# A change to a kernel

A Trainium2 kernel in raw Bass. Each change is traced through the code before it is run; then its result is given, and at the end why.

## The inputs

From the reference program:

~~~python
D_MODEL = 1024
BATCH = 1
SEQ = 1024
DEPTH = 1
N_HEADS = 8
HEAD_DIM = 64
ATTN_WIDTH = N_HEADS * HEAD_DIM
IDX_HEADS = 8
IDX_DIM = 64
INDEX_TOPK_MAX = 256
CONV_WIDTH = 512
CONV_GROUPS = 8
CONV_K = 3
N_BRANCHES = 2
D_FF = 2816
FFN_CONV_K = 3
Q_BLOCK = 64
EPS = 1e-6
kernel_name = "hybrid_gated_dsa_shortconv_convffn"
SPLIT_SIZES = (
    ATTN_WIDTH,
    ATTN_WIDTH,
    ATTN_WIDTH,
    IDX_HEADS * IDX_DIM,
    IDX_DIM,
    IDX_HEADS,
    CONV_WIDTH,
    CONV_WIDTH,
    CONV_WIDTH,
    N_BRANCHES * D_MODEL,
)
IN_COLS = sum(SPLIT_SIZES)
_drawn_inputs = setup_inputs
def setup_inputs(seed: int = 0) -> dict:
    key = jax.random.key(seed)
    ks = jax.random.split(key, 16)
    f32 = jnp.float32
    def nrm(k, shape, scale):
        return jax.random.normal(k, shape, f32) * scale
    return {
        "x": jax.random.normal(ks[0], (BATCH, SEQ, D_MODEL), f32),
        "norm_mix_g": 1.0 + nrm(ks[1], (DEPTH, D_MODEL), 0.02),
        "w_in": nrm(ks[2], (DEPTH, D_MODEL, IN_COLS), D_MODEL ** -0.5),
        "b_gate": nrm(ks[3], (DEPTH, N_BRANCHES * D_MODEL), 0.02),
        "w_attn_out": nrm(ks[4], (DEPTH, ATTN_WIDTH, D_MODEL), ATTN_WIDTH ** -0.5),
        "conv_w": nrm(ks[5], (DEPTH, CONV_K, CONV_WIDTH), CONV_K ** -0.5),
        "w_conv_out": nrm(ks[6], (DEPTH, CONV_WIDTH, D_MODEL), CONV_WIDTH ** -0.5),
        "w_o": nrm(ks[7], (DEPTH, D_MODEL, D_MODEL), D_MODEL ** -0.5),
        "norm_ffn_g": 1.0 + nrm(ks[8], (DEPTH, D_MODEL), 0.02),
        "w_up": nrm(ks[9], (DEPTH, D_MODEL, 2 * D_FF), D_MODEL ** -0.5),
        "ffn_conv_w": nrm(ks[10], (DEPTH, FFN_CONV_K, 2 * D_FF), FFN_CONV_K ** -0.5),
        "w_down": nrm(ks[11], (DEPTH, D_FF, D_MODEL), D_FF ** -0.5),
        "norm_final_g": 1.0 + nrm(ks[12], (D_MODEL,), 0.02),
    }
def setup_inputs(seed=0):
    import zlib
    import numpy as np
    out = dict(_drawn_inputs(seed))
    spreads = {}
    factors = {'b_gate': 8.0, 'norm_ffn_g': 4.434, 'norm_final_g': 2.894}
    for name, (base, spread) in spreads.items():
        noise = np.random.default_rng([zlib.crc32(name.encode()), seed]).standard_normal(out[name].shape)
        drawn = base * np.exp(spread * noise) if base else spread * noise
        out[name] = __import__('jax').numpy.asarray(drawn.astype(out[name].dtype))
    for name, factor in factors.items():
        out[name] = (out[name] * factor).astype(out[name].dtype)
    return out
~~~

## The kernel

This version passes the check below. Parts that the changes do not touch are left out, as marked.

~~~python
from contextlib import ExitStack, contextmanager
import numpy as np
import concourse.bass as bass
from concourse import mybir
P = 128
D = 1024
S = 1024
DT = D // P
ST = S // P
NH = 8
HD = 64
PT_ = NH * HD // P
CW = 512
CT = CW // P
FF = 2816
FT = FF // P
TOPK = 256
EPS = 1e-6
HALF = 512
Q0, K0, V0 = 0, 512, 1024
IQ0, IK0, IW0 = 1536, 2048, 2112
CH0, CB0, CC0, G0 = 2120, 2632, 3144, 3656
PAIRS = ST * PT_
C_IKW = 0
C_IQ = 1
C_CONV = 5
C_GROUP = 17
C_Q = 29
C_K = 33
C_V = 37
C_GA = 41
C_AO = 49
C_WO = 53
C_FF = 61
N_CHUNKS = 127
T_GMIX, T_GFFN, T_GFIN, T_BIAS = 0, 8, 16, 24
T_CONV = 40
T_FCONV = T_CONV + 3 * CT
N_CONST = T_FCONV + 3 * 2 * FT
TAKEN = -3e38
ACAUSAL = -1e38
UNCHOSEN = -2e38
MASKED = -1e30
def mask_at(t):
    return P * t * (t + 1) // 2
def wide(w):
    return w // PT_ >= 4
def s_names(w):
    return [("s", w, 0), ("s", w, 1)] if wide(w) else [("s", w)]
def pt_names(w):
    return [("pt", w, 0), ("pt", w, 1)] if wide(w) else [("pt", w, 0)]
def tickets():
    order = ["n0_sum", "n0_bc", "ikw", *[("iq", p) for p in range(PT_)], "iw_tok"]
    order += [("dots", t, h) for t in range(2, ST) for h in range(NH)]
    order += [("conv", n) for n in range(3 * CT)]
    for j in range(4):
        order += [("gc", 2 * j), ("gc", 2 * j + 1), ("co", 2 * j), ("co", 2 * j + 1)]
    order += [("q", p) for p in range(PT_)] + [("k", p) for p in range(PT_)]
    order += [("v", 0)]
    for p in range(1, PT_):
        order += [("v", p), ("vt", p - 1)]
    order += [("ga", 0), ("vt", PT_ - 1)] + [("ga", e) for e in range(1, DT)]
    order += s_names(0) + s_names(1)
    for w in range(PAIRS + 1):
        if w < PAIRS:
            order += pt_names(w)
        if w + 2 < PAIRS:
            order += s_names(w + 2)
        if w >= 1:
            order += [("o", w - 1)]
    order += [("ao", e) for e in range(DT)] + [("wo", e) for e in range(DT)]
    order += ["n1_sum", "n1_bc"]
    order += [("up", 0, m) for m in range(4)]
    for g in range(1, FT // 2):
        order += [("up", g, m) for m in range(4)] + [("dn", g - 1, e) for e in range(DT)]
    order += [("dn", FT // 2 - 1, e) for e in range(DT)]
    order += ["n2_sum", "n2_bc"]
    return {name: n for n, name in enumerate(order)}
def build(nc, xT, wts, consts, outT, bc_dram, ga_dram):
    f32, f32r = mybir.dt.float32, mybir.dt.float32r
    ALU, ACT = mybir.AluOpType, mybir.ActivationFunctionType
    ds = bass.ds
    U = tickets()
    scale = float(HD) ** -0.5
    iw_scale = float(NH) ** -0.5 * float(HD) ** -0.5
    KB = 1024
    base = 16512
    X = base
    Q = X + 64 * KB
    M = Q + 80 * KB
    W = M + 18 * KB
    G = W + 28 * KB
    Z = G + 8 * KB
    def at(name, shape, dt, where):
        return nc.alloc_sbuf_tensor_at(name, [P, *shape], dt, offset=where)
# ... lines 96 to 100 left out
    ident = at("ident", [P], f32, Z + 1024)
    ones = at("ones", [P], f32, Z + 1536)
    small = at("small", [64], f32, Z + 2048)
    iw_tok = at("iw_tok", [ST, NH], f32, Z + 2304)
    att_small = at("att_small", [4, 4], f32, Z + 2560)
    top8 = at("top8", [8], f32, Z + 2624)
    xn_hi = at("xn_hi", [DT, S], f32r, X)
    xn_lo = at("xn_lo", [DT, S], f32r, X + 32 * KB)
    x_in = at("x_in", [DT, S], f32, Q)
# ... lines 110 to 122 left out
    q_raw = at("q_raw", [PT_, S], f32, Q)
    k_hi = at("k_hi", [PT_, S], f32r, Q + 16 * KB)
    k_lo = at("k_lo", [PT_, S], f32r, Q + 32 * KB)
    v_hi = at("v_hi", [ST, NH * HD], f32r, Q + 48 * KB)
    v_lo = at("v_lo", [ST, NH * HD], f32r, Q + 64 * KB)
    mask = at("mask", [ST * (ST + 1) // 2 * P], f32, M)
    probs = at("probs", [2, 2, S], f32, X)
    qs_hi = at("qs_hi", [2, PT_, P], f32r, X + 16 * KB)
    qs_lo = at("qs_lo", [2, PT_, P], f32r, X + 20 * KB)
    pt_hi = at("pt_hi", [2, ST, 2 * P], f32r, X + 32 * KB)
    pt_lo = at("pt_lo", [2, ST, 2 * P], f32r, X + 48 * KB)
    at_hi = at("at_hi", [PT_, S], f32r, X + 32 * KB)
    at_lo = at("at_lo", [PT_, S], f32r, X + 48 * KB)
    gate_in = at("gate_in", [2, 2, S], f32, M)
# ... lines 137 to 145 left out
    with ctx:
        pair = [ctx.enter_context(nc.psum_tensor(f"pair{i}", [P, S], f32)) for i in range(4)]
        def sem(name):
            return ctx.enter_context(nc.semaphore(name))
# ... lines 150 to 153 left out
        out_ready = sem("out_ready")
# ... lines 155 to 167 left out
        ga_stored = [sem("ga_stored0"), sem("ga_stored1")]
        k_staged, k_lo_done, v_staged, v_lo_done = sem("k_staged"), sem("k_lo_done"), sem("v_staged"), sem("v_lo_done")
        qs_hi_done, qs_lo_done = sem("qs_hi_done"), sem("qs_lo_done")
        exp_done, recip_done, probs_done = sem("exp_done"), sem("recip_done"), sem("probs_done")
        pt_hi_done, at_hi_done, at_lo_done = sem("pt_hi_done"), sem("at_hi_done"), sem("at_lo_done")
        gate_loaded = [sem("gate_loaded0"), sem("gate_loaded1")]
        merged, mg_hi_done, mg_lo_done = sem("merged"), sem("mg_hi_done"), sem("mg_lo_done")
# ... lines 175 to 178 left out
        block = ctx.enter_context(nc.Block())
        def wait_output(eng, name, more=0):
            eng.wait_ge(out_ready, U[name] + 1 + more)
        def wait_evacuated(eng, name, laps=0):
            eng.wait_ge(evacuated[U[name] % 4], U[name] // 4 + 1 + laps)
        def psum(name):
            return pair[U[name] % 4]
        def freed(name):
            return evacuated[U[name] % 4]
        def logits_of(w, a):
            n = (w // PT_ + 1) * P
            return (("s", w, a), slice(0, n)) if wide(w) else (("s", w), slice(a * HALF, a * HALF + n))
        last_of = [("ikw")] + [("iq", p) for p in range(PT_)] + [("conv", n) for n in range(12)]
        for j in range(4):
            last_of += [("gc", 2 * j), ("gc", 2 * j + 1), ("co", 2 * j + 1)]
        last_of += [("q", p) for p in range(4)] + [("k", p) for p in range(4)] + [("v", p) for p in range(4)]
# ... lines 195 to 201 left out
        def _(sp):
            def load_chunk(c, lap=None):
                if c >= 3:
                    sp.wait_ge(w_lo_done, c - 2 + (0 if lap is None else 12 * lap))
                src = wts[c] if lap is None else wts[ds(c + 12 * lap, 1)].rearrange("a p n -> p (a n)")
                sp.dma_start(w_raw[:, c % 3].rearrange("p a b -> p (a b)"), src).then_inc(w_loaded[c % 3], 16)
# ... lines 208 to 210 left out
            for c in range(C_AO + 5):
# ... lines 212 to 218 left out
                if 0 <= e < DT:
                    wait_evacuated(sp, ("ga", e))
                    sp.dma_start(ga_dram[e], stage[:, e % 2]).then_inc(ga_stored[e % 2], 16)
            wait_evacuated(sp, s_names(PAIRS - 1)[-1])
            for n in range(2):
                sp.wait_ge(bc_stored[n], 16 * DT // 2)
                sp.wait_ge(ga_stored[n], 16 * DT // 2)
            for e in range(DT):
                if e >= 2:
                    sp.wait_ge(merged, e - 1)
                sp.dma_start(gate_in[:, e % 2, 0], ga_dram[e]).then_inc(gate_loaded[e % 2], 16)
                sp.dma_start(gate_in[:, e % 2, 1], bc_dram[e]).then_inc(gate_loaded[e % 2], 16)
                if e == 1:
                    wait_evacuated(sp, ("o", PAIRS - 1))
                    for d in range(DT):
                        sp.dma_start(h[:, d], xT[d]).then_inc(x_loaded[d], 16)
            for c in range(C_AO + 5, C_FF + 6):
                load_chunk(c)
# ... lines 237 to 239 left out
            for d in range(DT):
                sp.wait_ge(out_scaled, d + 1)
                sp.dma_start(outT[d], nrm_x[:, d % 2]).then_inc(out_stored[d % 2], 16)
            for n in range(2):
                sp.wait_ge(out_stored[n], 16 * DT // 2)
        @block.tensor
        def _(pe):
            def take_pair(name, more=0, laps=0):
                if U[name] >= 4:
                    pe.wait_ge(evacuated[U[name] % 4], U[name] // 4 + laps)
            def three(out, w_h, w_l, x_h, x_l, first, last):
                nc.tensor.matmul(out, w_h, x_h, start=first, stop=False)
                nc.tensor.matmul(out, w_h, x_l, start=False, stop=False)
                return nc.tensor.matmul(out, w_l, x_h, start=False, stop=last)
            def product(name, slot, blocks, x_h, x_l, each_k=None):
                for half in range(2):
                    cols = slice(half * HALF, (half + 1) * HALF)
                    for n, b in enumerate(blocks):
                        if each_k is not None and half == 0:
                            each_k(n)
                        last = three(psum(name)[:, cols], w_hi[:, slot, b], w_lo[:, slot, b],
                                     x_h(n)[:, cols], x_l(n)[:, cols], n == 0, n == len(blocks) - 1)
                last.then_inc(out_ready, 1)
            def chunk(c, names, x_h, x_l, each_k=None, lap=None, laps_psum=0):
                pe.wait_ge(w_lo_done, c + 1 + (0 if lap is None else 12 * lap))
                per = 8 // len(names)
                for n, name in enumerate(names):
                    take_pair(name, laps=laps_psum)
                    product(name, c % 2, range(n * per, (n + 1) * per), x_h, x_l, each_k)
# ... lines 269 to 285 left out
            def from_xn():
                return (lambda k: xn_hi[:, k]), (lambda k: xn_lo[:, k])
# ... lines 288 to 323 left out
            def v_transposes(p):
                take_pair(("vt", p))
                wait_evacuated(pe, ("v", p))
                for t in range(ST):
                    last = nc.tensor.transpose(psum(("vt", p))[:, t * P:(t + 1) * P],
                                               stage[:, 0, t * P:(t + 1) * P], ident[:])
                last.then_inc(out_ready, 1)
            for p in range(PT_):
                chunk(C_V + p, [("v", p)], *from_xn())
# ... lines 333 to 335 left out
            v_transposes(PT_ - 1)
            for e in range(1, DT):
                chunk(C_GA + e, [("ga", e)], *from_xn())
            def logits(w):
                t, p = divmod(w, PT_)
                pe.wait_ge(qs_lo_done, t + 1)
                for name in s_names(w):
                    take_pair(name)
                for a in range(2):
                    r = slice(HD * a, HD * a + HD)
                    name, c = logits_of(w, a)
                    for k0 in range(0, (t + 1) * P, HALF):
                        k1 = min(k0 + HALF, (t + 1) * P)
                        last = three(psum(name)[:, c.start + k0:c.start + k1],
                                     qs_hi[r, t % 2, p], qs_lo[r, t % 2, p],
                                     k_hi[r, p, k0:k1], k_lo[r, p, k0:k1], True, True)
                    if wide(w) or a == 1:
                        last.then_inc(out_ready, 1)
            def transpose_probs(w):
                for b, name in enumerate(pt_names(w)):
                    take_pair(name)
                    for a in range(2):
                        pe.wait_ge(probs_done, 2 * w + a + 1)
                        for kb in range(4 * b, min(4 * b + 4, w // PT_ + 1)):
                            col = (2 * (kb - 4 * b) + a) * P
                            last = nc.tensor.transpose(psum(name)[:, col:col + P],
                                                       probs[:, w % 2, a, kb * P:(kb + 1) * P], ident[:])
                    last.then_inc(out_ready, 1)
            def probs_times_v(w):
                t, p = divmod(w, PT_)
                take_pair(("o", w))
                for name in pt_names(w):
                    wait_evacuated(pe, name)
                for kb in range(t + 1):
                    last = three(psum(("o", w))[:, 0:2 * P], v_hi[:, kb, p * P:(p + 1) * P],
                                 v_lo[:, kb, p * P:(p + 1) * P], pt_hi[:, w % 2, kb], pt_lo[:, w % 2, kb],
                                 kb == 0, kb == t)
                last.then_inc(out_ready, 1)
            pe.wait_ge(k_lo_done, PT_)
            pe.wait_ge(v_lo_done, PT_)
            logits(0)
            logits(1)
            for w in range(PAIRS + 1):
                if w < PAIRS:
                    transpose_probs(w)
                if w + 2 < PAIRS:
                    logits(w + 2)
                if w >= 1:
                    probs_times_v(w - 1)
            for j in range(4):
                chunk(C_AO + j, [("ao", 2 * j), ("ao", 2 * j + 1)], lambda k: at_hi[:, k], lambda k: at_lo[:, k],
                      each_k=(lambda k: pe.wait_ge(at_lo_done, k + 1)) if j == 0 else None)
            for e in range(DT):
                chunk(C_WO + e, [("wo", e)], lambda k: mg_hi[:, k], lambda k: mg_lo[:, k],
                      each_k=(lambda k: pe.wait_ge(mg_lo_done, k + 1)) if e == 0 else None)
            norm(1)
            def up(g, c, more=None, laps=0):
                for m in range(4):
                    chunk(c + m, [("up", g, m)], lambda k: xm_hi[:, k], lambda k: xm_lo[:, k],
                          each_k=(lambda k: pe.wait_ge(norm_lo, DT + k + 1)) if g == 0 and m == 0 else None,
                          lap=more, laps_psum=laps)
            def down(g, c, more=None, laps=0):
                pe.wait_ge(u_lo_done, 2 * g + 2 + (0 if more is None else 4 * more))
                for n in range(2):
                    chunk(c + n, [("dn", g, 4 * n + e) for e in range(4)],
                          lambda k: u_hi[:, g % 2, k], lambda k: u_lo[:, g % 2, k], lap=more, laps_psum=laps)
# ... lines 402 to 409 left out
        def _(act):
            A = nc.scalar
            def split(c, lap=None):
                act.wait_ge(w_loaded[c % 3], 16 * (c // 3 + 1) + (0 if lap is None else 64 * lap))
                if c >= 2:
                    wait_output(act, last_of[c - 2], 0 if lap is None else 24 * lap)
                A.copy(w_hi[:, c % 2], w_raw[:, c % 3]).then_inc(w_hi_done, 1)
            def norm(n, src, arrived):
                for d in range(DT):
                    arrived(d)
                    if DT * n + d >= 2:
                        act.wait_ge(acc_done, DT * n + d - 1)
                    A.activation(stage[:, d % 2], src[:, d], ACT.Square).then_inc(square_done, 1)
                act.wait_ge(var_done, n + 1)
                A.activation(small[:, 8:16], small[:, 0:8], ACT.Sqrt).then_inc(sqrt_done, 1)
            def norm_split(n, hi):
                for d in range(DT):
                    act.wait_ge(scaled_done, DT * n + d + 1)
                    A.copy(hi[:, d], nrm_x[:, d % 2]).then_inc(norm_hi, 1)
            def after(c):
                split(c + 2)
# ... lines 431 to 455 left out
            def conv_hi(p):
                act.wait_ge(conv_step, 5 * (p + 1))
                A.copy(cv_hi[:, p], conv_b[:, p]).then_inc(conv_hi_done, 1)
# ... lines 459 to 502 left out
            def v_split(p):
                wait_output(act, ("vt", p))
                src = psum(("vt", p))[:].rearrange("p (t c) -> p t c", c=P)
                if p:
                    act.wait_ge(v_lo_done, p)
                A.copy(stage[:, 1], psum(("vt", p))[:]).then_inc(v_staged, 1)
                A.copy(v_hi[:, :, p * P:(p + 1) * P], src).then_inc(freed(("vt", p)), 1)
# ... lines 510 to 519 left out
            for e in range(DT):
# ... lines 521 to 528 left out
                A.activation(stage[:, e % 2], psum(("ga", e))[:], ACT.Sigmoid,
                             bias=const[:, T_BIAS + e:T_BIAS + e + 1]).then_inc(freed(("ga", e)), 1)
                after(C_GA + e)
            def q_split(t):
                if t == 0:
                    wait_output(act, ("ga", DT - 1))
                else:
                    wait_output(act, s_names(PT_ * (t - 1))[-1])
                A.copy(qs_hi[:, t % 2], q_raw[:, :, t * P:(t + 1) * P]).then_inc(qs_hi_done, 1)
            def exponentials(w, a):
                n = (w // PT_ + 1) * P
                x = probs[:, w % 2, a, 0:n]
                wait_evacuated(act, logits_of(w, a)[0])
                k = 2 * (w % 2) + a
                A.activation(x, x, ACT.Exp, scale=-1.0, bias=att_small[:, 0, k:k + 1],
                             accum_out=att_small[:, 1, k:k + 1]).then_inc(exp_done, 1)
            def probs_hi(w, b):
                n = 2 * P * (min(4 * b + 4, w // PT_ + 1) - 4 * b)
                name = ("pt", w, b)
                wait_output(act, name)
                if w >= 2:
                    wait_output(act, ("o", w - 2))
                A.copy(pt_hi[:, w % 2, 4 * b:4 * b + n // (2 * P)], psum(name)[:, 0:n]).then_inc(pt_hi_done, 1)
            def outputs(w):
                t, p = divmod(w, PT_)
                name = ("o", w)
                wait_output(act, name)
                cols = slice(t * P, (t + 1) * P)
                A.copy(q_raw[0:HD, p, cols], psum(name)[0:HD, 0:P])
                A.copy(q_raw[HD:P, p, cols], psum(name)[HD:P, P:2 * P]).then_inc(freed(name), 1)
            q_split(0)
            exponentials(0, 0)
            exponentials(0, 1)
            for w in range(PAIRS + 2):
                if w >= 2:
                    outputs(w - 2)
                if w < PAIRS:
                    probs_hi(w, 0)
                if w + 1 < PAIRS:
                    exponentials(w + 1, 0)
                if w < PAIRS and wide(w):
                    probs_hi(w, 1)
                if w + 1 < PAIRS:
                    exponentials(w + 1, 1)
                if w % PT_ == 1 and w // PT_ + 1 < ST:
                    q_split(w // PT_ + 1)
            wait_evacuated(act, ("o", PAIRS - 1))
            for p in range(PT_):
                A.copy(at_hi[:, p], q_raw[:, p]).then_inc(at_hi_done, 1)
            for e in range(DT):
                act.wait_ge(merged, e + 1)
                A.copy(mg_hi[:, e], stage[:, e % 2]).then_inc(mg_hi_done, 1)
                if e % 2:
                    after(C_AO + e // 2)
            def h_ready(e):
                wait_evacuated(act, ("wo", e))
                if e == 0:
                    act.wait_ge(mg_lo_done, DT)
# ... lines 587 to 596 left out
            def tap2(g, m, col, more=0, laps=0, wait_slot=True):
                wait_output(act, ("up", g, m), more)
                A.activation(ff_t[:, m], psum(("up", g, m))[:], ACT.Copy, scale=const[:, col]).then_inc(tap2_done, 1)
# ... lines 600 to 619 left out
            def ffn_hi(g, a, groups, j):
                act.wait_ge(ff_done, 2 * groups + a + 1)
                A.copy(u_hi[:, g % 2, a], ff_t[:, 2 * a + 1]).then_inc(u_hi_done, 1)
# ... lines 623 to 640 left out
        def _(pool):
            G_ = nc.gpsimd
            def lo(c, lap=None):
                pool.wait_ge(w_hi_done, c + 1 + (0 if lap is None else 12 * lap))
                G_.tensor_tensor(w_lo[:, c % 2], w_raw[:, c % 3], w_hi[:, c % 2].bitcast(f32),
                                 ALU.subtract).then_inc(w_lo_done, 1)
# ... lines 647 to 690 left out
            def v_lo_part(p):
                pool.wait_ge(v_staged, p + 1)
                wait_evacuated(pool, ("vt", p))
                G_.tensor_tensor(v_lo[:, :, p * P:(p + 1) * P],
                                 stage[:, 1].rearrange("p (t c) -> p t c", c=P),
                                 v_hi[:, :, p * P:(p + 1) * P].bitcast(f32), ALU.subtract).then_inc(v_lo_done, 1)
            for p in range(PT_):
                lo(C_V + p + 2)
# ... lines 699 to 701 left out
            v_lo_part(PT_ - 1)
            for c in range(C_GA + 3, C_AO + 2):
                lo(c)
            for v in range(2 * PAIRS):
                w, a = divmod(v, 2)
                x = probs[:, w % 2, a, 0:(w // PT_ + 1) * P]
                k = 2 * (w % 2) + a
                pool.wait_ge(recip_done, v + 1)
                G_.tensor_scalar(x, x, att_small[:, 2, k:k + 1], None, ALU.mult).then_inc(probs_done, 1)
            for c in range(C_AO + 2, C_FF + 6):
                lo(c)
            def u_lo_part(g, a, n):
                pool.wait_ge(u_hi_done, n)
                G_.tensor_tensor(u_lo[:, g % 2, a], ff_t[:, 2 * a + 1], u_hi[:, g % 2, a].bitcast(f32),
                                 ALU.subtract).then_inc(u_lo_done, 1)
            u_lo_part(0, 0, 1)
            u_lo_part(0, 1, 2)
# ... lines 719 to 728 left out
        def _(dve):
            V = nc.vector
            steps = {}
            def step(s, ins):
                steps[s.name] = steps.get(s.name, 0) + 1
                ins.then_inc(s, 1)
                dve.wait_ge(s, steps[s.name])
            def accumulate(n, d):
                dve.wait_ge(square_done, DT * n + d + 1)
                if DT * n + d:
                    dve.wait_ge(acc_done, DT * n + d)
                if d == 0:
                    if n:
                        wait_output(dve, f"n{n - 1}_sum")
                    V.tensor_copy(nrm_acc[:], stage[:, 0]).then_inc(acc_done, 1)
                else:
                    V.tensor_tensor(nrm_acc[:], nrm_acc[:], stage[:, d % 2], ALU.add).then_inc(acc_done, 1)
# ... lines 746 to 770 left out
                def low(d):
                    dve.wait_ge(norm_hi, DT * n + d + 1)
                    V.tensor_tensor(lo_[:, d], nrm_x[:, d % 2], hi[:, d].bitcast(f32),
                                    ALU.subtract).then_inc(norm_lo, 1)
# ... lines 775 to 829 left out
            def choose(t):
                score = mask[:, mask_at(t):mask_at(t + 1)]
                V.tensor_scalar(score, score, UNCHOSEN, MASKED, ALU.is_gt, ALU.mult).then_inc(mask_done, 1)
            def convolve(p):
                for n in range(3):
                    wait_evacuated(dve, ("conv", 3 * p + n))
                def tap(k):
                    return const[:, T_CONV + k * CT + p:T_CONV + k * CT + p + 1]
                u, y, b = conv_c[:, p], conv_h[:, p], conv_b[:, p]
                step(conv_step, V.tensor_tensor(u, u, y, ALU.mult))
                step(conv_step, V.tensor_scalar(y, u, tap(2), None, ALU.mult))
                step(conv_step, V.scalar_tensor_tensor(y[:, 1:S], u[:, 0:S - 1], tap(1), y[:, 1:S], ALU.mult, ALU.add))
                step(conv_step, V.scalar_tensor_tensor(y[:, 2:S], u[:, 0:S - 2], tap(0), y[:, 2:S], ALU.mult, ALU.add))
                step(conv_step, V.tensor_tensor(b, b, y, ALU.mult))
            ROUNDS = TOPK // 8
# ... lines 845 to 855 left out
            for t in range(5, ST):
                topk_rounds(t, ROUNDS)
                choose(t)
            dve.wait_ge(mask_done, ST - 2)
            def q_split(t):
                dve.wait_ge(qs_hi_done, t + 1)
                V.tensor_tensor(qs_lo[:, t % 2], q_raw[:, :, t * P:(t + 1) * P], qs_hi[:, t % 2].bitcast(f32),
                                ALU.subtract).then_inc(qs_lo_done, 1)
            def masked_max(w, a):
                t = w // PT_
                n = (t + 1) * P
                name, cols = logits_of(w, a)
                wait_output(dve, name)
                if w >= 2:
                    wait_output(dve, pt_names(w - 2)[-1])
                k = 2 * (w % 2) + a
                ins = V.tensor_tensor_reduce(out=probs[:, w % 2, a, 0:n], in0=psum(name)[:, cols],
                                             in1=mask[:, mask_at(t):mask_at(t + 1)], scale=-scale, scalar=3e38,
                                             op0=ALU.add, op1=ALU.min, accum_out=att_small[:, 0, k:k + 1])
                if wide(w) or a == 1:
                    ins.then_inc(freed(name), 1)
            def reciprocal(w, a):
                k = 2 * (w % 2) + a
                dve.wait_ge(exp_done, 2 * w + a + 1)
                V.reciprocal(att_small[:, 2, k:k + 1], att_small[:, 1, k:k + 1]).then_inc(recip_done, 1)
            pt_seen = [0]
            def probs_lo(w, b):
                n = 2 * P * (min(4 * b + 4, w // PT_ + 1) - 4 * b)
                blocks = slice(4 * b, 4 * b + n // (2 * P))
                name = ("pt", w, b)
                pt_seen[0] += 1
                dve.wait_ge(pt_hi_done, pt_seen[0])
                V.tensor_tensor(pt_lo[:, w % 2, blocks], psum(name)[:, 0:n], pt_hi[:, w % 2, blocks].bitcast(f32),
                                ALU.subtract).then_inc(freed(name), 1)
            q_split(0)
            for a in range(2):
                masked_max(0, a)
            for a in range(2):
                reciprocal(0, a)
            for w in range(PAIRS):
                more = w + 1 < PAIRS
                if more:
                    masked_max(w + 1, 0)
                    if not wide(w + 1):
                        masked_max(w + 1, 1)
                probs_lo(w, 0)
                if more:
                    if wide(w + 1):
                        masked_max(w + 1, 1)
                    reciprocal(w + 1, 0)
                if wide(w):
                    probs_lo(w, 1)
                if more:
                    reciprocal(w + 1, 1)
                if w % PT_ == 1 and w // PT_ + 1 < ST:
                    q_split(w // PT_ + 1)
            for p in range(PT_):
                dve.wait_ge(at_hi_done, p + 1)
                V.tensor_tensor(at_lo[:, p], q_raw[:, p], at_hi[:, p].bitcast(f32), ALU.subtract).then_inc(at_lo_done, 1)
            def merge_lo(e):
                dve.wait_ge(mg_hi_done, e + 1)
                V.tensor_tensor(mg_lo[:, e], stage[:, e % 2], mg_hi[:, e].bitcast(f32),
                                ALU.subtract).then_inc(mg_lo_done, 1)
            for e in range(DT):
                wait_output(dve, ("ao", e))
# ... lines 921 to 930 left out
            def add_to_h(name, e, more=0):
                wait_output(dve, name, more)
                V.tensor_tensor(h[:, e], psum(name)[:], h[:, e], ALU.add).then_inc(freed(name), 1)
# ... lines 934 to 941 left out
            def conv_taps(g, m, groups, i=None):
                j = 0 if i is None else i
                base_col = T_FCONV + 12 * g + 3 * m
                def tap(k):
                    return const[:, base_col + k:base_col + k + 1] if i is None else const[:, ds(base_col + k + 24 * i, 1)]
                t, src = ff_t[:, m], psum(("up", g, m))
                dve.wait_ge(tap2_done, 4 * groups + m + 1)
                V.scalar_tensor_tensor(t[:, 1:S], src[:, 0:S - 1], tap(1), t[:, 1:S], ALU.mult,
                                       ALU.add).then_inc(tap1_done, 1)
                dve.wait_ge(tap1_done, 4 * groups + m + 1)
                V.scalar_tensor_tensor(t[:, 2:S], src[:, 0:S - 2], tap(0), t[:, 2:S], ALU.mult,
                                       ALU.add).then_inc(freed(("up", g, m)), 1)
            def gate_times_value(g, a, groups, i=None):
                j = 0 if i is None else i
                dve.wait_ge(silu_done, 2 * groups + a + 1)
                wait_evacuated(dve, ("up", g, 2 * a + 1), 6 * j)
                V.tensor_tensor(ff_t[:, 2 * a + 1], ff_t[:, 2 * a + 1], stage[:, a], ALU.mult).then_inc(ff_done, 1)
            def ffn_group(g, i=None):
                groups = g if i is None else g + 2 * i
                conv_taps(g, 0, groups, i)
                conv_taps(g, 1, groups, i)
                gate_times_value(g, 0, groups, i)
                conv_taps(g, 2, groups, i)
                conv_taps(g, 3, groups, i)
                gate_times_value(g, 1, groups, i)
# ... lines 967 to 987 left out
    def cols(w, c0):
        return w[:, c0:c0 + P].reshape(-1, P, P).transpose(1, 0, 2)
# ... lines 990 to 996 left out
    def two(w, j):
        return np.concatenate([cols(w, (2 * j) * P), cols(w, (2 * j + 1) * P)], axis=1)
# ... lines 999 to 1005 left out
    def up(g):
        return [cols(w_up, c) for a in range(2) for c in ((2 * g + a) * P, FF + (2 * g + a) * P)]
    def down(g):
        rows = w_down[2 * g * P:(2 * g + 2) * P]
        return [np.concatenate([cols(rows, (4 * n + e) * P) for e in range(4)], axis=1) for n in range(2)]
# ... lines 1011 to 1015 left out
def kernel(**inputs):
# ... lines 1017 to 1022 left out
    def per_channel(v):
        return v.reshape(-1, P).T
# ... lines 1025 to 1032 left out
    ins = [nc.dram_tensor(n, v.shape, f32, kind="ExternalInput").ap() for n, v in arrays.items()]
    out = nc.dram_tensor("outT_dram", (DT, P, S), f32, kind="ExternalOutput").ap()
    bc_dram = nc.dram_tensor("bc_dram", (DT, P, S), f32, kind="Internal").ap()
    ga_dram = nc.dram_tensor("ga_dram", (DT, P, S), f32, kind="Internal").ap()
# ... lines 1037 to 1041 left out
~~~

## The check

Each version is built for the chip and then run in the instruction-level simulator with its race detector on. The run must end, and the outputs must be finite and agree with the reference within bounds. A version can fail by a data race, a semaphore race, a deadlock, NaN or inf, wrong values, a read of memory that it has not written, or a refusal by the build. The simulator fills memory that was never written with NaN and refuses most reads of bytes that still belong to an earlier tile. The race detector takes semaphore waits and drains, with what follows from them, as order. Queue order serves between TensorE's matmuls and transposes, except in the row-tile case below; on another engine it does not order a compute instruction's write after an earlier compute instruction's read, whatever the distance. It also counts as data races, when nothing orders them, two engines on one PSUM bank and 32-partition quadrant, reads included; two matmuls from different row tiles of one tiling mode into one bank and quadrant; and two Pool instructions in which different Q7 cores both read or both write the same 16 partitions, the cores being counted from each operand's start partition. A wait on an engine's compute instruction covers its earlier compute instructions. Most reads of SBUF or PSUM bytes last written under another tensor's name are refused, padding included.

## Change 1, to the kernel above

~~~diff
--- before.py
+++ after.py
@@ -48,7 +48,7 @@
 def s_names(w):
     return [("s", w, 0), ("s", w, 1)] if wide(w) else [("s", w)]
 def pt_names(w):
-    return [("pt", w, 0), ("pt", w, 1)] if wide(w) else [("pt", w, 0)]
+    return [("pt", w, 0), ("pt", w, 1)] if wide(w) else [("pt", w)]
 def tickets():
     order = ["n0_sum", "n0_bc", "ikw", *[("iq", p) for p in range(PT_)], "iw_tok"]
     order += [("dots", t, h) for t in range(2, ST) for h in range(NH)]
@@ -62,12 +62,13 @@
     order += [("ga", 0), ("vt", PT_ - 1)] + [("ga", e) for e in range(1, DT)]
     order += s_names(0) + s_names(1)
     for w in range(PAIRS + 1):
-        if w < PAIRS:
-            order += pt_names(w)
-        if w + 2 < PAIRS:
-            order += s_names(w + 2)
+        t, p = divmod(w, PT_)
+        a, b = (pt_names(w) if w < PAIRS else []), (s_names(w + 2) if w + 2 < PAIRS else [])
+        order += a[:1] + b[:1] + a[1:] + b[1:]
         if w >= 1:
             order += [("o", w - 1)]
+        if p == PT_ - 1:
+            order += [("sums", t)]
     order += [("ao", e) for e in range(DT)] + [("wo", e) for e in range(DT)]
     order += ["n1_sum", "n1_bc"]
     order += [("up", 0, m) for m in range(4)]
@@ -102,8 +103,10 @@
     ones = at("ones", [P], f32, Z + 1536)
     small = at("small", [64], f32, Z + 2048)
     iw_tok = at("iw_tok", [ST, NH], f32, Z + 2304)
-    att_small = at("att_small", [4, 4], f32, Z + 2560)
-    top8 = at("top8", [8], f32, Z + 2624)
+    negmax = at("negmax", [4], f32, Z + 2560)
+    sums = at("sums", [2, NH], f32, Z + 2592)
+    top8 = at("top8", [8], f32, Z + 2656)
+    recips = at("recips", [2, NH], f32, Z + 2688)
     xn_hi = at("xn_hi", [DT, S], f32r, X)
     xn_lo = at("xn_lo", [DT, S], f32r, X + 32 * KB)
     x_in = at("x_in", [DT, S], f32, Q)
@@ -129,8 +132,10 @@
     probs = at("probs", [2, 2, S], f32, X)
     qs_hi = at("qs_hi", [2, PT_, P], f32r, X + 16 * KB)
     qs_lo = at("qs_lo", [2, PT_, P], f32r, X + 20 * KB)
-    pt_hi = at("pt_hi", [2, ST, 2 * P], f32r, X + 32 * KB)
-    pt_lo = at("pt_lo", [2, ST, 2 * P], f32r, X + 48 * KB)
+    rc_wide = at("rc_wide", [2, PT_, P], f32, X + 24 * KB)
+    rc_tok = at("rc_tok", [2, PT_, P], f32, X + 28 * KB)
+    pt_hi = at("pt_hi", [2, ST, 2, P], f32r, X + 32 * KB)
+    pt_lo = at("pt_lo", [2, ST, 2, P], f32r, X + 48 * KB)
     at_hi = at("at_hi", [PT_, S], f32r, X + 32 * KB)
     at_lo = at("at_lo", [PT_, S], f32r, X + 48 * KB)
     gate_in = at("gate_in", [2, 2, S], f32, M)
@@ -168,7 +173,8 @@
         ga_stored = [sem("ga_stored0"), sem("ga_stored1")]
         k_staged, k_lo_done, v_staged, v_lo_done = sem("k_staged"), sem("k_lo_done"), sem("v_staged"), sem("v_lo_done")
         qs_hi_done, qs_lo_done = sem("qs_hi_done"), sem("qs_lo_done")
-        exp_done, recip_done, probs_done = sem("exp_done"), sem("recip_done"), sem("probs_done")
+        exp_done, recip_done = sem("exp_done"), sem("recip_done")
+        rc_widened, at_scaled = sem("rc_widened"), sem("at_scaled")
         pt_hi_done, at_hi_done, at_lo_done = sem("pt_hi_done"), sem("at_hi_done"), sem("at_lo_done")
         gate_loaded = [sem("gate_loaded0"), sem("gate_loaded1")]
         merged, mg_hi_done, mg_lo_done = sem("merged"), sem("mg_hi_done"), sem("mg_lo_done")
@@ -188,6 +194,9 @@
         def logits_of(w, a):
             n = (w // PT_ + 1) * P
             return (("s", w, a), slice(0, n)) if wide(w) else (("s", w), slice(a * HALF, a * HALF + n))
+        def transposed(w, a):
+            n = (w // PT_ + 1) * P
+            return (("pt", w, a), slice(0, n)) if wide(w) else (("pt", w), slice(a * HALF, a * HALF + n))
         last_of = [("ikw")] + [("iq", p) for p in range(PT_)] + [("conv", n) for n in range(12)]
         for j in range(4):
             last_of += [("gc", 2 * j), ("gc", 2 * j + 1), ("co", 2 * j + 1)]
@@ -229,7 +238,7 @@
                 sp.dma_start(gate_in[:, e % 2, 0], ga_dram[e]).then_inc(gate_loaded[e % 2], 16)
                 sp.dma_start(gate_in[:, e % 2, 1], bc_dram[e]).then_inc(gate_loaded[e % 2], 16)
                 if e == 1:
-                    wait_evacuated(sp, ("o", PAIRS - 1))
+                    sp.wait_ge(at_scaled, ST)
                     for d in range(DT):
                         sp.dma_start(h[:, d], xT[d]).then_inc(x_loaded[d], 16)
             for c in range(C_AO + 5, C_FF + 6):
@@ -336,30 +345,30 @@
             v_transposes(PT_ - 1)
             for e in range(1, DT):
                 chunk(C_GA + e, [("ga", e)], *from_xn())
-            def logits(w):
+            def logits(w, a):
                 t, p = divmod(w, PT_)
-                pe.wait_ge(qs_lo_done, t + 1)
-                for name in s_names(w):
+                r = slice(HD * a, HD * a + HD)
+                name, c = logits_of(w, a)
+                if a == 0:
+                    pe.wait_ge(qs_lo_done, t + 1)
+                if wide(w) or a == 0:
                     take_pair(name)
-                for a in range(2):
-                    r = slice(HD * a, HD * a + HD)
-                    name, c = logits_of(w, a)
-                    for k0 in range(0, (t + 1) * P, HALF):
-                        k1 = min(k0 + HALF, (t + 1) * P)
-                        last = three(psum(name)[:, c.start + k0:c.start + k1],
-                                     qs_hi[r, t % 2, p], qs_lo[r, t % 2, p],
-                                     k_hi[r, p, k0:k1], k_lo[r, p, k0:k1], True, True)
-                    if wide(w) or a == 1:
-                        last.then_inc(out_ready, 1)
-            def transpose_probs(w):
-                for b, name in enumerate(pt_names(w)):
+                for k0 in range(0, (t + 1) * P, HALF):
+                    k1 = min(k0 + HALF, (t + 1) * P)
+                    last = three(psum(name)[:, c.start + k0:c.start + k1],
+                                 qs_hi[r, t % 2, p], qs_lo[r, t % 2, p],
+                                 k_hi[r, p, k0:k1], k_lo[r, p, k0:k1], True, True)
+                if wide(w) or a == 1:
+                    last.then_inc(out_ready, 1)
+            def transpose_probs(w, a):
+                name, c = transposed(w, a)
+                if wide(w) or a == 0:
                     take_pair(name)
-                    for a in range(2):
-                        pe.wait_ge(probs_done, 2 * w + a + 1)
-                        for kb in range(4 * b, min(4 * b + 4, w // PT_ + 1)):
-                            col = (2 * (kb - 4 * b) + a) * P
-                            last = nc.tensor.transpose(psum(name)[:, col:col + P],
-                                                       probs[:, w % 2, a, kb * P:(kb + 1) * P], ident[:])
+                pe.wait_ge(exp_done, 2 * w + a + 1)
+                for kb in range(w // PT_ + 1):
+                    last = nc.tensor.transpose(psum(name)[:, c.start + kb * P:c.start + (kb + 1) * P],
+                                               probs[:, w % 2, a, kb * P:(kb + 1) * P], ident[:])
+                if wide(w) or a == 1:
                     last.then_inc(out_ready, 1)
             def probs_times_v(w):
                 t, p = divmod(w, PT_)
@@ -368,20 +377,37 @@
                     wait_evacuated(pe, name)
                 for kb in range(t + 1):
                     last = three(psum(("o", w))[:, 0:2 * P], v_hi[:, kb, p * P:(p + 1) * P],
-                                 v_lo[:, kb, p * P:(p + 1) * P], pt_hi[:, w % 2, kb], pt_lo[:, w % 2, kb],
-                                 kb == 0, kb == t)
+                                 v_lo[:, kb, p * P:(p + 1) * P],
+                                 pt_hi[:, w % 2, kb].rearrange("p a q -> p (a q)"),
+                                 pt_lo[:, w % 2, kb].rearrange("p a q -> p (a q)"), kb == 0, kb == t)
+                last.then_inc(out_ready, 1)
+            def reciprocals(t):
+                name = ("sums", t)
+                take_pair(name)
+                pe.wait_ge(rc_widened, t + 1)
+                for p in range(PT_):
+                    last = nc.tensor.transpose(psum(name)[:, p * P:(p + 1) * P], rc_wide[:, t % 2, p], ident[:])
                 last.then_inc(out_ready, 1)
             pe.wait_ge(k_lo_done, PT_)
             pe.wait_ge(v_lo_done, PT_)
-            logits(0)
-            logits(1)
+            for w in range(2):
+                for a in range(2):
+                    logits(w, a)
             for w in range(PAIRS + 1):
-                if w < PAIRS:
-                    transpose_probs(w)
-                if w + 2 < PAIRS:
-                    logits(w + 2)
+                if w < PAIRS and wide(w):
+                    for a in range(2):
+                        transpose_probs(w, a)
+                        if w + 2 < PAIRS:
+                            logits(w + 2, a)
+                elif w < PAIRS:
+                    for a in range(2):
+                        transpose_probs(w, a)
+                    for a in range(2):
+                        logits(w + 2, a)
                 if w >= 1:
                     probs_times_v(w - 1)
+                if w % PT_ == PT_ - 1:
+                    reciprocals(w // PT_)
             for j in range(4):
                 chunk(C_AO + j, [("ao", 2 * j), ("ao", 2 * j + 1)], lambda k: at_hi[:, k], lambda k: at_lo[:, k],
                       each_k=(lambda k: pe.wait_ge(at_lo_done, k + 1)) if j == 0 else None)
@@ -536,19 +562,21 @@
                     wait_output(act, s_names(PT_ * (t - 1))[-1])
                 A.copy(qs_hi[:, t % 2], q_raw[:, :, t * P:(t + 1) * P]).then_inc(qs_hi_done, 1)
             def exponentials(w, a):
-                n = (w // PT_ + 1) * P
-                x = probs[:, w % 2, a, 0:n]
+                t, p = divmod(w, PT_)
+                x = probs[:, w % 2, a, 0:(t + 1) * P]
                 wait_evacuated(act, logits_of(w, a)[0])
-                k = 2 * (w % 2) + a
-                A.activation(x, x, ACT.Exp, scale=-1.0, bias=att_small[:, 0, k:k + 1],
-                             accum_out=att_small[:, 1, k:k + 1]).then_inc(exp_done, 1)
-            def probs_hi(w, b):
-                n = 2 * P * (min(4 * b + 4, w // PT_ + 1) - 4 * b)
-                name = ("pt", w, b)
+                if t >= 2 and p == 0 and a == 0:
+                    act.wait_ge(recip_done, t - 1)
+                k, c = 2 * (w % 2) + a, 2 * p + a
+                A.activation(x, x, ACT.Exp, scale=-1.0, bias=negmax[:, k:k + 1],
+                             accum_out=sums[:, t % 2, c:c + 1]).then_inc(exp_done, 1)
+            def probs_hi(w, a):
+                name, c = transposed(w, a)
                 wait_output(act, name)
-                if w >= 2:
+                if w >= 2 and a == 0:
                     wait_output(act, ("o", w - 2))
-                A.copy(pt_hi[:, w % 2, 4 * b:4 * b + n // (2 * P)], psum(name)[:, 0:n]).then_inc(pt_hi_done, 1)
+                A.copy(pt_hi[:, w % 2, 0:w // PT_ + 1, a],
+                       psum(name)[:, c].rearrange("p (k q) -> p k q", q=P)).then_inc(pt_hi_done, 1)
             def outputs(w):
                 t, p = divmod(w, PT_)
                 name = ("o", w)
@@ -556,23 +584,30 @@
                 cols = slice(t * P, (t + 1) * P)
                 A.copy(q_raw[0:HD, p, cols], psum(name)[0:HD, 0:P])
                 A.copy(q_raw[HD:P, p, cols], psum(name)[HD:P, P:2 * P]).then_inc(freed(name), 1)
+            def reciprocals(t):
+                wait_output(act, ("sums", t))
+                if t >= 2:
+                    act.wait_ge(at_scaled, t - 1)
+                A.copy(rc_tok[:, t % 2].rearrange("p a b -> p (a b)"),
+                       psum(("sums", t))[:, 0:PT_ * P]).then_inc(freed(("sums", t)), 1)
             q_split(0)
-            exponentials(0, 0)
-            exponentials(0, 1)
+            for w in range(2):
+                for a in range(2):
+                    exponentials(w, a)
             for w in range(PAIRS + 2):
                 if w >= 2:
                     outputs(w - 2)
+                if w % PT_ == 0 and w:
+                    reciprocals(w // PT_ - 1)
                 if w < PAIRS:
-                    probs_hi(w, 0)
-                if w + 1 < PAIRS:
-                    exponentials(w + 1, 0)
-                if w < PAIRS and wide(w):
-                    probs_hi(w, 1)
-                if w + 1 < PAIRS:
-                    exponentials(w + 1, 1)
-                if w % PT_ == 1 and w // PT_ + 1 < ST:
+                    for a in range(2):
+                        probs_hi(w, a)
+                if w + 2 < PAIRS:
+                    for a in range(2):
+                        exponentials(w + 2, a)
+                if w % PT_ == 0 and w // PT_ + 1 < ST:
                     q_split(w // PT_ + 1)
-            wait_evacuated(act, ("o", PAIRS - 1))
+            act.wait_ge(at_scaled, ST)
             for p in range(PT_):
                 A.copy(at_hi[:, p], q_raw[:, p]).then_inc(at_hi_done, 1)
             for e in range(DT):
@@ -702,12 +737,23 @@
             v_lo_part(PT_ - 1)
             for c in range(C_GA + 3, C_AO + 2):
                 lo(c)
-            for v in range(2 * PAIRS):
-                w, a = divmod(v, 2)
-                x = probs[:, w % 2, a, 0:(w // PT_ + 1) * P]
-                k = 2 * (w % 2) + a
-                pool.wait_ge(recip_done, v + 1)
-                G_.tensor_scalar(x, x, att_small[:, 2, k:k + 1], None, ALU.mult).then_inc(probs_done, 1)
+            def widen(t):
+                pool.wait_ge(recip_done, t + 1)
+                if t >= 2:
+                    wait_output(pool, ("sums", t - 2))
+                G_.tensor_copy(rc_wide[:, t % 2].rearrange("p a (b c) -> p (a b) c", c=HD),
+                               recips[:, t % 2].unsqueeze(2).to_broadcast([P, NH, HD])).then_inc(rc_widened, 1)
+            def scale_outputs(t):
+                wait_evacuated(pool, ("sums", t))
+                for p in range(PT_):
+                    wait_evacuated(pool, ("o", PT_ * t + p))
+                x = q_raw[:, :, t * P:(t + 1) * P]
+                G_.tensor_tensor(x, x, rc_tok[:, t % 2], ALU.mult).then_inc(at_scaled, 1)
+            for t in range(ST):
+                widen(t)
+                if t:
+                    scale_outputs(t - 1)
+            scale_outputs(ST - 1)
             for c in range(C_AO + 2, C_FF + 6):
                 lo(c)
             def u_lo_part(g, a, n):
@@ -867,48 +913,39 @@
                 name, cols = logits_of(w, a)
                 wait_output(dve, name)
                 if w >= 2:
-                    wait_output(dve, pt_names(w - 2)[-1])
+                    wait_output(dve, transposed(w - 2, a)[0])
                 k = 2 * (w % 2) + a
                 ins = V.tensor_tensor_reduce(out=probs[:, w % 2, a, 0:n], in0=psum(name)[:, cols],
                                              in1=mask[:, mask_at(t):mask_at(t + 1)], scale=-scale, scalar=3e38,
-                                             op0=ALU.add, op1=ALU.min, accum_out=att_small[:, 0, k:k + 1])
+                                             op0=ALU.add, op1=ALU.min, accum_out=negmax[:, k:k + 1])
                 if wide(w) or a == 1:
                     ins.then_inc(freed(name), 1)
-            def reciprocal(w, a):
-                k = 2 * (w % 2) + a
-                dve.wait_ge(exp_done, 2 * w + a + 1)
-                V.reciprocal(att_small[:, 2, k:k + 1], att_small[:, 1, k:k + 1]).then_inc(recip_done, 1)
-            pt_seen = [0]
-            def probs_lo(w, b):
-                n = 2 * P * (min(4 * b + 4, w // PT_ + 1) - 4 * b)
-                blocks = slice(4 * b, 4 * b + n // (2 * P))
-                name = ("pt", w, b)
-                pt_seen[0] += 1
-                dve.wait_ge(pt_hi_done, pt_seen[0])
-                V.tensor_tensor(pt_lo[:, w % 2, blocks], psum(name)[:, 0:n], pt_hi[:, w % 2, blocks].bitcast(f32),
-                                ALU.subtract).then_inc(freed(name), 1)
+            def probs_lo(w, a):
+                name, c = transposed(w, a)
+                blocks = slice(0, w // PT_ + 1)
+                dve.wait_ge(pt_hi_done, 2 * w + a + 1)
+                ins = V.tensor_tensor(pt_lo[:, w % 2, blocks, a],
+                                      psum(name)[:, c].rearrange("p (k q) -> p k q", q=P),
+                                      pt_hi[:, w % 2, blocks, a].bitcast(f32), ALU.subtract)
+                if wide(w) or a == 1:
+                    ins.then_inc(freed(name), 1)
             q_split(0)
-            for a in range(2):
-                masked_max(0, a)
-            for a in range(2):
-                reciprocal(0, a)
+            for w in range(2):
+                for a in range(2):
+                    masked_max(w, a)
             for w in range(PAIRS):
-                more = w + 1 < PAIRS
-                if more:
-                    masked_max(w + 1, 0)
-                    if not wide(w + 1):
-                        masked_max(w + 1, 1)
-                probs_lo(w, 0)
-                if more:
-                    if wide(w + 1):
-                        masked_max(w + 1, 1)
-                    reciprocal(w + 1, 0)
-                if wide(w):
-                    probs_lo(w, 1)
-                if more:
-                    reciprocal(w + 1, 1)
-                if w % PT_ == 1 and w // PT_ + 1 < ST:
-                    q_split(w // PT_ + 1)
+                t, p = divmod(w, PT_)
+                if p == PT_ - 1:
+                    dve.wait_ge(exp_done, NH * (t + 1))
+                    if t >= 2:
+                        dve.wait_ge(rc_widened, t - 1)
+                    V.reciprocal(recips[:, t % 2], sums[:, t % 2]).then_inc(recip_done, 1)
+                for a in range(2):
+                    probs_lo(w, a)
+                    if w + 2 < PAIRS:
+                        masked_max(w + 2, a)
+                if p == 0 and t + 1 < ST:
+                    q_split(t + 1)
             for p in range(PT_):
                 dve.wait_ge(at_hi_done, p + 1)
                 V.tensor_tensor(at_lo[:, p], q_raw[:, p], at_hi[:, p].bitcast(f32), ALU.subtract).then_inc(at_lo_done, 1)
~~~

### Trace

1. The hunks in order.
 - `pt_names` gives one name for narrow w (w < 16).
 - `tickets` interleaves pt and s names and adds `("sums", t)` at p == 3.
 - `att_small` is split into `negmax`, `sums`, `recips`; `top8` moves to Z+2656.
 - `rc_wide`, `rc_tok` are new at X+24K and X+28K; `pt_hi`, `pt_lo` gain a head dimension.
 - `probs_done` goes; `rc_widened`, `at_scaled` come; `transposed` is new.
 - SP's h loads wait for `at_scaled`.
 - PE: `logits` and `transpose_probs` go per head; `reciprocals` is new.
 - ACT: exponentials run two pairs ahead; `probs_hi` goes per head; `reciprocals` is new; `q_split` moves to p == 0.
 - Pool: probability scaling is replaced by `widen` and `scale_outputs`.
 - DVE: one reciprocal per tile, new order of `probs_lo`/`masked_max`.

2. Do tickets match PE's issue order? Narrow w: tickets pt(w), s(w+2), o(w-1); PE issues transposes for both heads, then both logits, then o. At w=14 the tickets are pt14, s16_0, s16_1, o13, and the `elif` branch issues exactly that. At w=16 they are pt0, s18_0, pt1, s18_1, o15, as the wide branch. At w=30 and 31: pt0, pt1, o. Sums follows o(w-1) at w=3,...,31; w=32 has p=0 and only o31. Eight tickets are added, a multiple of 4, so later tickets keep their PSUM pairs. The order agrees.

3. Does slot reuse close a cycle? Narrow: pt(w+1) needs the ticket four back, o(w-2), freed by ACT at iteration w before `probs_hi(w)`. s(w+3) needs pt(w): DVE passes `masked_max(w+2,0)` first, whose s(w+2) PE has already issued. o(w) needs s(w+2). After sums, pt(w+1) needs pt(w), and pt(w+2) needs sums, which ACT frees at iteration w+1 after `outputs(w-1)`. Each is behind work already issued.

4. Wide: pt(w)0 needs s(w+1)0; s(w+2)0 needs pt(w-1)1; pt(w)1 needs s(w+1)1; s(w+2)1 needs o(w-2), freed at the start of ACT iteration w; o(w-1) needs pt(w)0. With sums, pt(w+1)1 needs o(w-1), freed by ACT before it waits for sums, which PE issued already. Boundary w=15: s17_0 needs s16_0, o14 needs o13, sums3 needs pt15. Tail: pt31_0 needs o28, sums7 needs o29 (ACT iteration 31), o31 needs pt31_0, ao0 needs pt31_1. No cycle.

5. Do the reciprocal waits close one? DVE at w=4t+3 waits `exp_done` 8(t+1); exp(4t+3) is issued at ACT iteration 4t+1 from a `masked_max` of DVE iteration 4t+1. Pool runs widen0, widen1, scale0, widen2, scale1. PE sums(t) needs widen(t), which stands behind scale(t-2), needing o(4t-5), freed at ACT iteration 4t-3. ACT `reciprocals(t)` needs `at_scaled` t-1, namely scale(t-2), already reachable. For t=7 ACT takes it at w=32; outputs(31) follows at 33, then scale(7). It ends at 8.

6. Is `sums` overwritten early? exp of tile t writes half t%2 after `recip_done` t-1, which is the reciprocal of tile t-2. Columns 2p+a cover 0 to 7, all written before DVE reads eight. `recips` half t%2 is rewritten after `rc_widened` t-1, tile t-2's copy. `negmax` column k is rewritten by `masked_max(w+2,a)` after the transpose of (w,a), which itself waited for the exp.

7. Probabilities buffer: `wait_output(dve, transposed(w - 2, a)[0])` holds the write behind PE's read; PE waited `exp_done` 2w+a+1. In the narrow case the shared name is output only after head 1, covering both. At w=16, `transposed(14,a)` correctly gives the narrow name.

8. `pt_hi` half w%2: ACT waits o(w-2) at a==0, and that product waited for pt(w-2) evacuated, so DVE's read of the old `pt_hi` is also over. `pt_hi_done` rises twice per w, matching 2w+a+1. DVE writes `pt_lo` after that. PSUM banks: narrow heads lie at columns 0 and 512, separate banks, so ACT on head 1 beside DVE on head 0 does not meet the Trainium skill's PSUM rule of collisions per bank and quadrant. Wide heads have separate pairs. Free fires after DVE's last read, itself after ACT's.

9. `q_split(t+1)` at w=4t waits s(4t)'s last output, behind tile t-1's last logits, freeing half (t+1)%2. PE needs it at logits(4t+4), issued at w=4t+2, so it arrives earlier on ACT and DVE. Outputs of tile t overwrite `q_raw` only after o, whose logits waited `qs_lo_done`; both original reads are over.

10. Does the scale factor land on the right element? `recips` [token, 2p+a] is widened to [128, 8, 64], viewed as [128, 4, 128]; transposing block p gives [channel, token], channels 0 to 63 head 0 and 64 to 127 head 1. `outputs` writes the same layout. Four blocks fill 512 columns, one bank. Deferring 1/sum past the product is algebraically the same; exp values are at most 1 and the sum is at least about 1.

11. Legality: Pool touches only SBUF (`q_raw`, `rc_tok`, `recips`, `rc_wide`); the Trainium skill forbids PSUM there. The broadcast is a zero step on a source. All operands start at partition 0, so Pool cores keep their own partitions.

12. Space: `probs` ends at X+16K, `qs` at X+24K, `rc_wide` 4 KiB to X+28K, `rc_tok` to X+32K where `pt_hi` starts. `xn_hi` bytes there were last read for ga, and widen(0) follows that through s0 and recip. Small area: negmax 2560–2576, sums 2592–2656, top8 2656–2688, recips 2688–2752. Some allocation lines are left out, so a neighbour at Z+2688 cannot be excluded; no printed one exists.

13. Reuse by h and `at_hi`: `rc_widened`-fed transposes precede sums7 evacuated, which precedes the last scale; scale(7) also waits o28 to o31. So `at_scaled` 8 covers v, pt, rc and q_raw uses for both SP and ACT. `at_hi` then reads scaled data, and DVE's `at_lo` follows `at_hi_done`. The mask's last reader is still `masked_max(31,1)`, covered by SP's wait on s31_1.

14. Rc buffers: `widen(t)` waits output of sums(t-2) before rewriting `rc_wide`; ACT waits `at_scaled` t-1 before rewriting `rc_tok`, tile t-2. Pool waits sums evacuated before reading it.

15. Nothing printed fails. The riskiest new access is Pool's in-place scaling of `q_raw`, closed by its four `wait_evacuated(pool, ("o", PT_ * t + p))` and by ACT's wait for `at_scaled` 8. The residual doubt is the unseen allocations near Z. The forecast is a pass.

Verdict before the run: it passes the check (chance of passing: 88 in 100).

### Result

The version passed the check.

## Why change 1 passed

A near version failed with a data race:

~~~text
RaceCondition: Single-core race (core 0)
WRITE(h_96) without proper synchronization with prior op READ(rc_tok_88) which is Pool instruction #103, but this WRITE is only synchronized with Pool instructions through #102. The current op is SDMA packets on HWDGE queue of SP (qSPDynamicHW) engines 0,1,2,3,4,5,6,7,8,9,10,11,12,13,14,15 (#90 on engine 0).
Prior Instruction I-7834 :  PL TensorTensor wait:S[evacuated2]>=58 out=[dt.float32@q_raw_78_set+768:[[4096, 128], [1024, 4], [1, 128]]] in=[dt.float32@q_raw_78_set+768:[[4096, 128], [1024, 4], [1, 128]], dt.float32@rc_tok_88_set:[[1024, 128], [1, 512]]] op=AluOpType.mult  update:S[at_scaled]++1
[cut]
~~~

From that version to this one:

~~~diff
--- before.py
+++ after.py
@@ -239,5 +239,5 @@
                 sp.dma_start(gate_in[:, e % 2, 1], bc_dram[e]).then_inc(gate_loaded[e % 2], 16)
                 if e == 1:
-                    wait_evacuated(sp, ("o", PAIRS - 1))
+                    sp.wait_ge(at_scaled, ST)
                     for d in range(DT):
                         sp.dma_start(h[:, d], xT[d]).then_inc(x_loaded[d], 16)
~~~

The easiest place to break is the reload of `h`. Softmax normalisation now runs on Pool after the product, so Pool reads `rc_tok` and `q_raw` later than anything `("o", 31)` proves. `sp.wait_ge(at_scaled, ST)` covers `scale_outputs(7)` and Pool's earlier work.

The near version kept `wait_evacuated(sp, ("o", PAIRS - 1))`. That evacuation is ACT's `outputs(31)`, issued after `reciprocals(7)`. `reciprocals(7)` depends on `rc_widened` reaching 8, so on `widen(7)`, and on `at_scaled` reaching only 6, so on `scale_outputs(5)`. Pool issues `widen(7)` immediately before `scale_outputs(6)`. This matches the message: synchronized through #102, while #103 reads `rc_tok`. Its `q_raw` offset 768 is 6 × 128, tile 6. `scale_outputs(7)` is unprotected too by the code; the message does not name it.

In the kernel before the change the same SP wait sufficed. Pool's last multiply raised `probs_done`, PE's transposes waited for it, and `("o", 31)` followed them.

The deciding rule is the message's and the check's: a write needs a semaphore path from another engine's prior read of the same bytes. The line that declares `h` is left out, but the message shows the overlap with `rc_tok`. The Trainium skill has DMA waits made on the issuing sequencer, so SP's wait decides. A chip run of the near version is not run.

The trace in hindsight. The forecast was right. Step 13 decided it: `at_scaled` at 8 covers Pool's last uses before SP reloads `h`, and ACT's `at_hi` copies wait for the same value. Step 5's Pool order, with widen(t) standing behind scale(t-2), also fits the near version's #102 and #103. The ticket distances in steps 3 and 4, including the boundary at 15 and the tail, recount correctly. Step 12 left open a possible unseen neighbour of `recips` at Z+2688; the simulator pass settles that for this check. Step 13 relied on an overlap of `h` whose declaration is left out; the near message confirms it for `rc_tok`.

To carry over. When a stage moves later in the chain, check each wait that guards reuse of its buffers: it must cover the new last reader, not the instruction that used to come last.
